# A change to a kernel

A Trainium2 kernel in Tile. Each change is traced through the code before it is run; then its result is given, and at the end why.

## The inputs

From the reference program:

~~~python
D_MODEL = 1024
BATCH = 1
SEQ = 1024
DEPTH = 1
D_MIX = D_MODEL
POOL_WIDTH = D_MIX // 4
POOL_WINDOWS = (2, 4, 8, 16)
N_POOL_GROUPS = len(POOL_WINDOWS)
POOL_GROUP_DIM = POOL_WIDTH // N_POOL_GROUPS
SSD_WIDTH = D_MIX - POOL_WIDTH
SSD_HEAD_DIM = 64
SSD_HEADS = SSD_WIDTH // SSD_HEAD_DIM
SSD_GROUPS = 4
SSD_HEADS_PER_GROUP = SSD_HEADS // SSD_GROUPS
SSD_STATE = 128
SSD_CONV = 4
SSD_CHUNK = 128
SSD_CONV_DIM = SSD_WIDTH + 2 * SSD_GROUPS * SSD_STATE
IN_PROJ_DIM = POOL_WIDTH + SSD_WIDTH + SSD_CONV_DIM + SSD_HEADS
N_EXPERT_GROUPS = 4
EXPERTS_PER_GROUP = 8
N_EXPERTS = N_EXPERT_GROUPS * EXPERTS_PER_GROUP
TOP_K = 2
EXPERT_FF = 512
MOE_BLOCK = 128
NORM_EPS = 1e-6
N_MIXERS = 4
HEAD_DIM = 64
N_Q_HEADS = D_MODEL // HEAD_DIM
N_KV_HEADS = 4
GQA_GROUP = N_Q_HEADS // N_KV_HEADS
ATTN_Q_DIM = N_Q_HEADS * HEAD_DIM
ATTN_KV_DIM = N_KV_HEADS * HEAD_DIM
ATTN_IN_DIM = ATTN_Q_DIM + 2 * ATTN_KV_DIM
SWA_WINDOW = 128
SWA_BLOCK = 128
MOBA_BLOCK = 256
def setup_inputs(seed=0):
    out = dict(first_inputs(seed))
    for name, value in second_inputs(seed + 1).items():
        if name != "x":
            out[name + "_2"] = value
    return out
def setup_inputs(seed=0):
    import zlib
    import numpy as np
    out = dict(_drawn_inputs(seed))
    spreads = {}
    factors = {'b_group': 6.06,
     'b_router': 4.984,
     'norm_mix_2': 5.799,
     'norm_ffn_2': 4.076,
     'swa_sinks_2': 31.464}
    for name, (base, spread) in spreads.items():
        noise = np.random.default_rng([zlib.crc32(name.encode()), seed]).standard_normal(out[name].shape)
        drawn = base * np.exp(spread * noise) if base else spread * noise
        out[name] = __import__('jax').numpy.asarray(drawn.astype(out[name].dtype))
    for name, factor in factors.items():
        out[name] = (out[name] * factor).astype(out[name].dtype)
    return out
~~~

## The kernel

This version passes the check below. Parts that the changes do not touch are left out, as marked.

~~~python
from collections import deque
from contextlib import ExitStack
import numpy as _np
import concourse.bacc as _bacc
import concourse.bass as bass
import concourse.tile as _tile
from concourse import mybir
from concourse.masks import make_identity
F32 = mybir.dt.float32
F32R = mybir.dt.float32r
BF16 = mybir.dt.bfloat16
I32 = mybir.dt.int32
# ... lines 13 to 19 left out
KC = 8
P = 128
# ... lines 22 to 26 left out
        self.k, self.slots, self.tiles = k, slots, {}
# ... lines 28 to 34 left out
class _K:
    def __init__(self, es, nc, tc, I, out, dump=None, stop=99):
        self.nc, self.tc, self.I, self.out = nc, tc, I, out
# ... lines 38 to 41 left out
        self.slab = ent(tc.tile_pool(name="slab", bufs=1))
        self.small = ent(tc.tile_pool(name="small", bufs=2))
        self.psum = ent(tc.tile_pool(name="psum", bufs=1, space=bass.MemoryType.PSUM))
        self.acc_i = 0
    def S(self, i, shape=(P, 1024), dt=F32):
        return self.slab.tile(list(shape), dt, name=f"s{i}")
# ... lines 48 to 53 left out
    def W1(self, name, shape, dt=F32):
        return self.small.tile(list(shape), dt, name=name, bufs=1)
    def bank(self, tag, shape=(P, 512), dt=F32):
        return self.psum.tile(list(shape), dt, name=tag)
    def acc(self, shape=(P, 512)):
        t = self.bank(f"a{self.acc_i % 3}", shape)
        self.acc_i += 1
        return t
    def constants(self):
        nc, I = self.nc, self.I
        cr = self.S(31, [8, P])
        nc.sync.dma_start(cr, I["c"].rearrange("a (b p) -> (a b) p", p=P))
        self.ident = self.C("ident", [P, P])
        make_identity(nc, self.ident)
        pc = self.bank("t0")
        nc.tensor.transpose(pc[:, :8], cr, self.ident[:8, :8])
        self.cs = self.C("cs", [P, 8])
        nc.scalar.activation(self.cs, pc[:, :8], AF.Silu)
        self.ones = self.C("ones", [P, P])
        nc.vector.memset(self.ones, 1.0)
        self.mhalf = self.C("mhalf", [P, 1])
        nc.vector.memset(self.mhalf, -0.5)
        jp = self.S(13, [P, P], I32)
        nc.gpsimd.iota(jp, pattern=[[1, P]], base=0, channel_multiplier=-1)
        self.tri = self.C("tri", [P, P])
        nc.vector.tensor_scalar(self.tri, jp, 0.0, None, op0=ALU.is_ge)
        st = self.S(11, [P, P])
        st2 = self.S(12, [P, P])
        rows = lambda name, n: I[name].flatten_outer_dims().rearrange("a (b p) -> (a b) p", p=P) \
            if len(I[name].shape) > 1 else I[name].rearrange("(b p) -> b p", p=P)
        q = []
        self.vecs = {}
        r = 0
        for name, n in (("b_ada", 48), ("conv_w", 56), ("conv_b", 14)):
            q.append((st[r:r + n], rows(name, n)))
            self.vecs[name] = (0, r)
            r += n
        n1 = r
        r = 0
        for name, n in (("ssd_norm_w", 6), ("pool_scale", 2), ("final_norm_w", 8),
                        ("norm_mix_2", 8), ("norm_ffn_2", 8)):
            q.append((st2[r:r + n], rows(name, n)))
            self.vecs[name] = (1, r)
            r += n
        n2 = r
        self.vec_rows = (st, n1, st2, n2)
        self.dtb = self.C("dtb", [P, 12])
        self.sel = self.C("sel", [P, 12])
        nc.vector.tensor_reduce(self.sel, self.ident.rearrange("p (g c) -> p c g", g=4)[:, 0:12], axis=AX.X, op=ALU.add)
        self.wdt = self.S(22, [P, KC, 32])
        nc.gpsimd.memset(self.wdt, 0.0)
        self.sums, self.rr = self.C("sums", [P, 8, 2]), self.C("rr", [P, 8])
        self.alog = self.C("alog", [P, 12])
        self.dsk = self.C("dsk", [P, 6])
        self.br = self.C("br", [P, 36])
        self.sink = self.C("sink", [P, 16])
        q.append((self.wdt[:, :, 0:12], I["w_in"].rearrange("a (k p) n -> (a p) k n", p=P)[:, :, 2816:2828]))
        q.append((self.dtb, _view(I["dt_bias"], 0, [[0, P], [1, 12]])))
        q.append((self.alog, _view(I["a_log"], 0, [[0, P], [1, 12]])))
        for h in range(2):
            q.append((self.dsk[64 * h:64 * h + 64], _view(I["d_skip"], h, [[0, 64], [2, 6]])))
        q.append((self.br[:, 0:4], _view(I["b_group"], 0, [[0, P], [1, 4]])))
        q.append((self.br[:, 4:36], _view(I["b_router"], 0, [[0, P], [1, 32]])))
        q.append((self.sink, _view(I["swa_sinks_2"], 0, [[0, P], [1, 16]])))
        self.little = q
    def vec_cols(self):
        nc = self.nc
        st, n1, st2, n2 = self.vec_rows
        pv = self.bank("t0")
        nc.tensor.transpose(pv[:, :n1], st[:n1], self.ident[:n1, :n1])
        nc.tensor.transpose(pv[:, 128:128 + n2], st2[:n2], self.ident[:n2, :n2])
        self.vc = self.C("vc", [P, 160])
        nc.vector.tensor_copy(self.vc[:, :n1], pv[:, :n1])
        nc.vector.tensor_copy(self.vc[:, 128:128 + n2], pv[:, 128:128 + n2])
        one = self.vcol("b_ada", 8, 8)
        nc.vector.tensor_scalar(one, one, 1.0, None, op0=ALU.add)
    def vcol(self, name, j, n=1):
        b, r = self.vecs[name]
        o = 128 * b + r + j
        return self.vc[:, o:o + n]
    def ada_first(self):
# ... lines 135 to 146 stand in the diff
                nc.sync.dma_start(raw, self.w_ada[:, k, part * 1024:(part + 1) * 1024])
                if self.little and (part, k) != (1, 7):
                    nc.sync.dma_start(*self.little.pop(0))
# ... lines 150 to 162 stand in the diff
        pm = self.bank("t1")
        for h in range(n):
            for j in range(8):
                nc.tensor.matmul(pm[:, h * 8 + j:h * 8 + j + 1], acc[h][:, j * P:(j + 1) * P],
                                 self.ones[:, 0:1], start=True, stop=True)
        o = part * 8
        nc.vector.tensor_add(self.modc[:, o:o + 8 * n], pm[:, :8 * n], self.vcol("b_ada", o, 8 * n))
        for h in range(n):
            if part + h in (1, 4):
                s = self.modc[:, o + 8 * h:o + 8 * h + 8]
                nc.vector.tensor_scalar(s, s, 1.0, None, op0=ALU.add)
    def ada_rest(self, part, ks):
        nc = self.nc
        if ks[0] == 0:
            self.ada_acc = self.S(40 + part % 2)
        for k in ks:
            raw = self.S((37, 38, 39, 42, 35, 36)[self.ada_i % 6])
            self.ada_i += 1
            nc.sync.dma_start(raw, self.w_ada[:, k, part * 1024:(part + 1) * 1024])
            if k == 0:
                nc.vector.tensor_scalar(self.ada_acc, raw, self.cs[:, 0:1], None, op0=ALU.mult)
            elif k == ks[0]:
                nc.vector.scalar_tensor_tensor(self.ada_acc, raw, self.cs[:, k:k + 1], self.ada_acc,
                                               op0=ALU.mult, op1=ALU.add)
            else:
                nc.scalar.activation(raw, raw, AF.Copy, scale=self.cs[:, k:k + 1])
                nc.gpsimd.tensor_add(self.ada_acc, self.ada_acc, raw)
        if ks[-1] == KC - 1:
            self.ada_due.append((self.ada_acc, part))
    def rstd(self, ss, out, n):
        self.nc.vector.tensor_scalar(out, ss, 1.0 / n, EPS, op0=ALU.mult, op1=ALU.add)
        self.nc.gpsimd.tensor_tensor(out, out, self.mhalf[:out.shape[0]].to_broadcast(list(out.shape)), op=ALU.pow)
    def h_transposed(self, xn, t0, scale, hi, lo, ks=range(KC)):
        nc = self.nc
        for k in ks:
            pt = self.acc()
            for i in range(4):
                nc.tensor.transpose(pt[:, i * P:(i + 1) * P], xn[i][:, k * P:(k + 1) * P], self.ident)
            a, b = hi(k, t0 // 4), lo(k, t0 // 4)
            nc.scalar.activation(a, pt, AF.Copy, scale=scale[:, k:k + 1])
            nc.vector.scalar_tensor_tensor(b, pt, scale[:, k:k + 1], a, op0=ALU.mult, op1=ALU.subtract)
    def w_load(self, w, col, m, ring):
        i = self.wi
        self.wi += 1
        raw = self.S(ring[0][i % len(ring[0])], [P, KC, m])
        self.nc.sync.dma_start(raw, w[:, :, col:col + m])
        return raw, m, ring[1][i % len(ring[1])], ring[2][i % len(ring[2])]
    def w_split(self, loaded):
        raw, m, h, l = loaded
        hi, lo = self.S(h, [P, KC, m], F32R), self.S(l, [P, KC, m], F32R)
        self.nc.scalar.activation(hi, raw, AF.Copy)
        self.nc.vector.tensor_sub(lo, raw, hi)
        return hi, lo
    def w_tile(self, w, col, m, ring):
        return self.w_split(self.w_load(w, col, m, ring))
    def proj_half(self, wt, m, hi, lo, h, evac):
        nc = self.nc
        wh, wl = wt
        ps = self.acc()
        for k in range(KC):
            for n, (a, b) in enumerate(((wh, hi), (wh, lo), (wl, hi))):
                nc.tensor.matmul(ps[:m], a[:, k, :], b(k, h),
                                 start=(k == 0 and n == 0), stop=(k == KC - 1 and n == 2))
        evac(h, ps)
    def proj_T(self, wt, m, hi, lo, evac):
        nc = self.nc
        wh, wl = wt
        ps = [self.acc(), self.acc()]
        for k in range(KC):
            for n, (a, b) in enumerate(((wh, hi), (wh, lo), (wl, hi))):
                for h in range(2):
                    nc.tensor.matmul(ps[h][:m], a[:, k, :], b(k, h),
                                     start=(k == 0 and n == 0), stop=(k == KC - 1 and n == 2))
        for h in range(2):
            evac(h, ps[h])
    def phase1(self):
        nc, I = self.nc, self.I
        self.wi = 0
        ring = ([16, 17], [18, 19], [20, 21])
        self.constants()
        self.modc = self.C("modc", [P, 48])
        self.w_ada = I["w_ada"].rearrange("a (k p) n -> (a p) k n", p=P)
        hi, lo = _Halves(self, (4, 5, 6, 7, 0, 1, 2, 3)), _Halves(self, (8, 9, 10, 11, 12, 13, 14, 15))
        sh1, sc1 = self.modc[:, 0:8], self.modc[:, 8:16]
        w_in = I["w_in"].rearrange("a (k p) n -> (a p) k n", p=P)
        dtb, alog, dsk = self.dtb, self.alog, self.dsk
        order = [(j, 1024 + j * P, P) for j in (0, 1, 2, 6, 7, 10, 11, 3, 4, 5, 8, 9, 12, 13)]
        order += [(f"u{j}", j * P, P) for j in range(2)] + [(f"z{j}", 256 + j * P, P) for j in range(3)]
        ready = {}
        def weights(name):
            while name not in ready or order:
                done = name in ready
                n, col, m = order.pop(0)
                ready[n] = self.w_tile(w_in, col, m, ring)
                if done:
                    break
            return ready.pop(name)
        xt, xT, rs = [], [self.S(23 + k) for k in range(8)], {}
        dtT = self.S(36)
        E = mybir.EngineType
        def load_x(t):
            xt.append(self.S((0, 1, 2, 3, 37, 38, 39, 40)[t]))
            nc.sync.dma_start(xt[t], I["x"][0, t * P:(t + 1) * P, :])
        def load_w():
            n, col, m = order.pop(0)
            return self.w_load(w_in, col, m, ring)
        def square(t):
            rs[t] = self.rr[:, t:t + 1]
            nc.vector.scalar_tensor_tensor(self.S(12 + t % 4), xt[t], 1.0, xt[t], op0=ALU.mult,
                                           op1=ALU.mult, accum_out=rs[t])
            self.rstd(rs[t], rs[t], D)
        def norm(t):
            nc.scalar.activation(xt[t], xt[t], AF.Copy, scale=rs[t])
        def turn(h, k, name):
            banks[h, k] = self.bank(name)
            for i in range(4):
                nc.tensor.transpose(banks[h, k][:, i * P:(i + 1) * P], xt[4 * h + i][:, k * P:(k + 1) * P], self.ident)
        def put(h, k):
# ... lines 281 to 287 stand in the diff
        def part_of(ps, wt, k, h):
            wh, wl = wt
            for n, (a, b) in enumerate(((wh, hi), (wh, lo), (wl, hi))):
# ... lines 291 to 296 stand in the diff
            nc.vector.memset(t_[:, 0:4], 0.0)
        cols = lambda j, h: cin[j][:, 4 + h * 512:4 + (h + 1) * 512]
        for t in range(4):
            load_x(t)
        with self.tc.manual_schedule(engines={E.PE, E.DVE, E.Activation, E.Pool}):
            for t in range(4):
# ... lines 303 to 331 stand in the diff
            ready[1] = self.w_split(wr[1])
            nc.scalar.activation(cols(0, 0), ps[0, 0], AF.Copy)
            names = ("t2", "t1", "a0", "a1", "a2", "r0", "t2", "t1")
            for k in range(6):
                turn(1, k, names[k])
            ps[1, 0] = self.bank("r1")
            for k in range(8):
                part_of(ps[1, 0], ready[1], k, 0)
            for k in range(8):
                put(1, k)
                if k < 2:
                    turn(1, 6 + k, names[6 + k])
                if k == 2:
                    nc.scalar.activation(cols(1, 0), ps[1, 0], AF.Copy)
                    ps[0, 1] = self.bank("a0")
                if k > 1:
                    part_of(ps[0, 1], ready[0], k - 2, 1)
            for k in (6, 7):
                part_of(ps[0, 1], ready[0], k, 1)
            evac_dt(1)
            nc.scalar.activation(cols(0, 1), ps[0, 1], AF.Copy)
            ps[1, 1] = self.bank("a1")
            for k in range(8):
                part_of(ps[1, 1], ready[1], k, 1)
            nc.scalar.activation(cols(1, 1), ps[1, 1], AF.Copy)
        pd = self.bank("t0")
        for c in range(8):
            nc.tensor.matmul(pd[:, c * 12:(c + 1) * 12], dtT[:, c * P:(c + 1) * P], self.sel, start=True, stop=True)
        xv = self.S(32, [P, 96])
        nc.vector.tensor_tensor(xv.rearrange("p (c h) -> p c h", h=12), pd[:, :96].rearrange("p (c h) -> p c h", h=12),
                                dtb[:, None, :].to_broadcast([P, 8, 12]), op=ALU.add)
        e = self.S(33, [P, 96])
        u = self.S(34, [P, 96])
        u2 = self.S(35, [P, 96])
        nc.vector.scalar_tensor_tensor(e, xv, -1.0, xv, op0=ALU.mult, op1=ALU.min)
        nc.scalar.activation(e, e, AF.Exp)
        nc.vector.tensor_scalar(u, e, 2.0, None, op0=ALU.add)
        nc.vector.reciprocal(u, u)
        nc.vector.tensor_mul(u, u, e)
        nc.vector.tensor_mul(u2, u, u)
        nc.vector.tensor_scalar(e, u2, 1.0 / 17, 1.0 / 15, op0=ALU.mult, op1=ALU.add)
        for n in (13, 11, 9, 7, 5, 3, 1):
            nc.vector.tensor_mul(e, e, u2)
            nc.vector.tensor_scalar(e, e, 1.0 / n, None, op0=ALU.add)
        nc.vector.tensor_mul(e, e, u)
        nc.vector.tensor_scalar(xv, xv, 0.0, None, op0=ALU.max)
        keep = self.S(22)
        dt = keep[:, 768:864].rearrange("p (c h) -> p c h", h=12)
        dtf = dt.rearrange("p c h -> p (c h)")
        nc.vector.scalar_tensor_tensor(dtf, e, 2.0, xv, op0=ALU.mult, op1=ALU.add)
        nc.scalar.activation(alog, alog, AF.Exp)
        dta = self.S(31, [P, 8, 12])
        nc.vector.scalar_tensor_tensor(dta, dt, -1.0, alog[:, None, :].to_broadcast([P, 8, 12]),
                                       op0=ALU.mult, op1=ALU.mult)
        dtaf = dta.rearrange("p c h -> p (c h)")
        pa = self.bank("t1")
        nc.tensor.matmul(pa[:, 0:96], self.tri, dtaf, start=True, stop=True)
        nc.tensor.matmul(pa[:, 128:224], self.ones, dtaf, start=True, stop=True)
        acs = keep[:, 864:960].rearrange("p (c h) -> p c h", h=12)
        dte = self.C("dte", [P, 8, 12])
        cdec = self.C("cdec", [P, 8, 12])
        nc.vector.tensor_copy(acs.rearrange("p c h -> p (c h)"), pa[:, 0:96])
        nc.vector.tensor_copy(cdec.rearrange("p c h -> p (c h)"), pa[:, 128:224])
        nc.vector.tensor_sub(dte, cdec, acs)
        nc.scalar.activation(dte, dte, AF.Exp)
        nc.scalar.activation(cdec, cdec, AF.Exp)
        xsT = [None] * 6
        BT = [None] * 4
        CT = [None] * 4
        slot_of = {}
        for j in range(6):
            slot_of[j] = 23 + j
        for j in range(4):
            slot_of[6 + j] = 29 + j
            slot_of[10 + j] = 33 + j
        self.ci = 0
        self.ada_due, self.ada_wait, self.ada_i = [], False, 0
        ada_plan = [(part, [0, 1, 2, 3]) if s == 0 else (part, [4, 5, 6, 7])
                    for part in (2, 3, 4, 5) for s in range(2)]
        def xbc(j):
            wt = weights(j) if j > 1 else None
            if len(self.ada_due) > 0 and self.ada_wait:
                a, part = self.ada_due.pop(0)
                self.ada_finish([a], part)
            self.ada_wait = len(self.ada_due) > 0
            if ada_plan:
                with ExitStack() as es:
                    if j == 0:
                        es.enter_context(self.tc.issue_after(self.hold.ins))
# ... lines 421 to 425 left out
            cw = lambda tap: self.vcol("conv_w", tap * 14 + j)
            def evac(h, ps):
                nc.scalar.activation(ci[:, 4 + h * 512:4 + (h + 1) * 512], ps, AF.Copy)
            if j > 1:
                self.proj_T(wt, P, hi, lo, evac)
            nc.vector.tensor_scalar(dst, ci[:, 4:1028], cw(3), self.vcol("conv_b", j),
# ... lines 432 to 438 left out
            elif j < 10:
# ... lines 440 to 444 left out
        def ssd(p, c):
            cs = slice(c * P, (c + 1) * P)
            hs = slice(6 * p, 6 * p + 6)
            pt = self.bank("t0")
# ... lines 449 to 456 left out
            pr = [self.bank("r0"), self.bank("r1")]
# ... lines 458 to 491 left out
            if c < 7:
                xcd = self.W1("xcd", [P, 6, 64])
                nc.gpsimd.tensor_tensor(xcd, xc, dte[:, c, hs, None].to_broadcast([P, 6, 64]), op=ALU.mult)
                pst = self.bank("t0")
# ... lines 496 to 514 left out
        def u_tile(j):
            wt = weights(f"u{j}")
            uT[j] = self.S(29 + j)
            self.proj_T(wt, P, hi, lo,
# ... lines 519 to 543 left out
        def pool_map(j, h):
            ps = self.acc()
            sl = slice(h * 512, h * 512 + 512)
            nc.tensor.matmul(ps, wp[j], uT[j][:, sl], start=True, stop=True)
            sc = self.vcol("pool_scale", j)
            nc.scalar.activation(hi(j, h), ps, AF.Copy, scale=sc)
            nc.vector.scalar_tensor_tensor(lo(j, h), ps, sc, hi(j, h), op0=ALU.mult, op1=ALU.subtract)
# ... lines 551 to 556 left out
        def group_norm(p, h):
# ... lines 558 to 569 left out
            for jj in (0, 2, 1):
                j = 3 * p + jj
                ps = self.acc()
# ... lines 573 to 575 left out
                nc.vector.scalar_tensor_tensor(yT[j][:, sl], yT[j][:, sl], self.vcol("ssd_norm_w", j), ps,
                                               op0=ALU.mult, op1=ALU.mult)
        def split_y(js, h):
            sl = slice(h * 512, h * 512 + 512)
            for j in js:
                nc.scalar.activation(hi(2 + j, h), yT[j][:, sl], AF.Copy)
                nc.vector.tensor_sub(lo(2 + j, h), yT[j][:, sl], hi(2 + j, h))
# ... lines 583 to 608 left out
        for j in range(3):
            self.proj_T(weights(f"z{j}"), P, hi, lo, z_evac(j))
# ... lines 611 to 614 left out
        ring = ([16, 17], [18, 19, 43], [20, 21, 44])
        self.wi = 0
        zw = [self.w_tile(w_in, 256 + j * P, P, ring) for j in (3, 4, 5)]
# ... lines 618 to 623 left out
        def z_half(j, h):
            self.proj_half(zw[j - 3], P, hi, lo, h, z_evac(j))
# ... lines 626 to 650 left out
        self.ychi, self.yclo = hi, lo
# ... lines 652 to 655 left out
    def bcast_into(self, dst, cols):
        nc = self.nc
        for h in range(2):
            ps = self.acc()
# ... lines 660 to 663 left out
    def w_rows(self, src, half, k, raw_slot, hi_slot, lo_slot):
        nc = self.nc
        raw = self.S(raw_slot)
        nc.sync.dma_start(raw, src)
        hi = self.S(hi_slot, dt=F32R)
        lo = self.S(lo_slot, dt=F32R)
        nc.scalar.activation(hi, raw, AF.Copy)
        nc.vector.tensor_sub(lo, raw, hi)
        return hi, lo
# ... lines 673 to 684 left out
    def phase2_weights(self):
        nc = self.nc
        def g1row(half):
            dst = self.W("m", [P, 512])
            ps = self.acc()
            for j in range(4):
                nc.tensor.transpose(ps[:, j * P:(j + 1) * P],
                                    self.modc[:, 16 + 4 * half + j:17 + 4 * half + j].to_broadcast([P, P]), self.ident)
# ... lines 693 to 696 left out
    def phase2(self):
        nc, I = self.nc, self.I
        V = nc.vector
        def tile_half(t, half, W, g):
            sl = slice(half * 512, half * 512 + 512)
            ps = self.acc()
# ... lines 703 to 734 left out
        with self.tc.manual_schedule(engines={E.DVE, E.Activation, E.Pool}):
# ... lines 736 to 748 left out
            mm(6, "t0")
# ... lines 750 to 764 left out
    def router_start(self):
        nc, I, tc = self.nc, self.I, self.tc
# ... lines 767 to 811 left out
        for last, add in self.STEPS:
# ... lines 813 to 824 left out
        self.sc2b = self.bcast_row(self.modc[:, 32:40], 37)
        self.sh2b = self.bcast_row(self.modc[:, 24:32], 38)
        wr = self.S(33, [P, KC, 36])
        nc.gpsimd.dma_start(wr[:, :, 0:4], I["w_group"].rearrange("a (k p) n -> (a p) k n", p=P))
        nc.gpsimd.dma_start(wr[:, :, 4:36], I["w_router"].rearrange("a (k p) n -> (a p) k n", p=P))
        self.lg = A("lg", [P, 8, 36])
        self.wr = A("wr", [P, KC, 36])
        V.tensor_tensor(self.wr, wr, self.modc[:, 32:40, None].to_broadcast([P, KC, 36]), op=ALU.mult)
        pl = self.bank("t0")
        for k in range(KC):
            nc.tensor.matmul(pl[:, 0:36], self.modc[:, 24 + k:25 + k].to_broadcast([P, P]), wr[:, k, :],
# ... lines 836 to 842 left out
    def logit_parts(self):
# ... lines 844 to 861 left out
        def mm(t, bank):
            pl[t] = self.bank(bank)
            for k in range(KC):
                nc.tensor.matmul(pl[t][:, 0:36], hT[t][:, k // 4, (k % 4) * P:(k % 4 + 1) * P], self.wr[:, k, :],
# ... lines 866 to 870 left out
    def logits(self, t):
# ... lines 872 to 877 left out
        mm(t, "t0")
# ... lines 879 to 893 left out
    def route(self, t0, t1):
# ... lines 895 to 899 left out
        n = t1 - t0
        ts_ = slice(t0, t1)
# ... lines 902 to 905 left out
        ix = A(f"ix{t0}", [P, n])
# ... lines 907 to 917 left out
        goh = A(f"goh{t0}", [P, n, 4])
        yield from top1(gl, 4, goh, self.gmx[:, ts_])
        V.tensor_scalar(goh, goh, -1.0, 1e30, op0=ALU.add, op1=ALU.mult)
        em = A(f"em{t0}", [P, n, 32])
# ... lines 922 to 927 left out
        if t0 == 0:
            self.pc, self.pk = self.bank("t1"), self.bank("t2")
            nc.tensor.matmul(self.pk[:, 0:256], onesb, zero, start=True, stop=False)
        for t in range(t0, t1):
            nc.tensor.matmul(self.pc[0:32, 0:32], onesb[:, 0:32], sb[:, t], start=(t == 0), stop=(t == 7))
        for t in range(t0, t1):
# ... lines 934 to 937 left out
    def dispatch(self):
# ... lines 939 to 972 left out
        rows = self.bank("t0")
# ... lines 974 to 986 left out
        at, ov = A("at", [P, 8, 32]), A("ov", [P, 8, 32])
        V.tensor_tensor(ov, rk, caprow, op=ALU.is_ge)
        V.tensor_tensor(at, rk, baserow, op=ALU.add)
        V.tensor_scalar(tl[:, 0:NTAIL], io[0:E_, 0:NTAIL], pi[0:E_, 0:1], None, op0=ALU.is_ge)
        nc.tensor.matmul(pi[0:1, 64:96], ioc[0:E_], poh, start=True, stop=True)
        nc.tensor.matmul(pi[0:1, 96:96 + NTAIL + 1], self.ones[0:E_, 0:1], tl, start=True, stop=True)
# ... lines 993 to 998 left out
        V.tensor_tensor(at, at, ov, op=ALU.add)
# ... lines 1000 to 1032 left out
        self.hold = V.tensor_scalar(self.toki, self.toki, 1, None, op0=ALU.logical_shift_right)
# ... lines 1034 to 1066 left out
    def gates(self):
# ... lines 1068 to 1096 left out
        for i, part in enumerate((gb, gl_)):
            V.tensor_tensor(gv[i], boh, part[:, :, None].to_broadcast([P, 16, NCOL]), op=ALU.mult)
        pg3 = self.bank("a2")
# ... lines 1100 to 1105 left out
        V.tensor_copy(self.gtp, parts_of(self.gt, self.bank("t0"))[:, 0:16])
# ... lines 1107 to 1114 left out
        for last, add in self.STEPS:
# ... lines 1116 to 1120 left out
    def phase4(self):
        nc, I = self.nc, self.I
# ... lines 1123 to 1126 left out
        self.bcast_into(self.g2b, self.modc[:, 40:48])
# ... lines 1128 to 1134 left out
        self.raws = tuple(range(4, 14)) + (30, 26, 38, 34, 18, 19, 0, 1, 2, 3, 20, 21, 43, 44, 17)
        self.yring = (41, 42, 22)
        PAIRS = (("a0", "a1"), ("a2", "t0"), ("t1", "t2"))
# ... lines 1138 to 1145 left out
        def raw_weights(src, i=None):
# ... lines 1147 to 1151 left out
            if self.rawi == self.AHEAD + 1 and self.hold:
                self.tc.add_manual_dep(load.ins, self.hold.ins.name,
# ... lines 1154 to 1156 left out
        def weights(src):
# ... lines 1158 to 1161 left out
            lo = self.S(27 + i, dt=F32R)
            with ExitStack() as es:
                if self.spi <= 3:
                    es.enter_context(self.tc.issue_after(self.hold.ins))
                    es.enter_context(self.tc.issue_after(self.hold_act.ins))
                nc.scalar.activation(hi, raw, AF.Copy)
                V.tensor_sub(lo, raw, hi)
            return hi, lo
# ... lines 1170 to 1294 left out
        for pi, p in enumerate(order):
# ... lines 1296 to 1311 left out
            if p == 0:
                with self.tc.issue_after(self.hold.ins):
# ... lines 1314 to 1324 left out
        self.xring, self.aring, self.raws = ((33,), (35,)), (14, 15), tuple(range(14))
# ... lines 1326 to 1353 left out
    def phase5(self):
        nc, I = self.nc, self.I
# ... lines 1356 to 1358 left out
        ring = ([16, 39], [34, 36, 41], [38, 31, 42])
        fm = self.C("fm", [P, 8])
        G.tensor_mul(fm, self.vcol("norm_mix_2", 0, 8), self.vcol("final_norm_w", 0, 8))
# ... lines 1362 to 1366 left out
        qw = self.qw + [self.w_tile(w, 2 * P, P, ring)]
        hi, lo = _Halves(self, (0, 1, 2, 3, 4, 5, 6, 7)), _Halves(self, (8, 9, 10, 11, 12, 13, 14, 15))
# ... lines 1369 to 1374 left out
        def turn(t, ks, banks):
            for k in ks:
                nc.tensor.transpose(banks[k][:, (t % 4) * P:(t % 4 + 1) * P], x[t][:, k * P:(k + 1) * P], self.ident)
        def split(h, k, banks):
            a, b = hi(k, h), lo(k, h)
            nc.scalar.activation(a, banks[k], AF.Copy, scale=fm[:, k:k + 1])
            V.scalar_tensor_tensor(b, banks[k], fm[:, k:k + 1], a, op0=ALU.mult, op1=ALU.subtract)
        def square(t, src, i):
            junk = self.W("hraw", [P, 1024], BF16)
            nc.scalar.activation(junk, src[t], AF.Square, accum_out=sums[:, t, i:i + 1])
# ... lines 1385 to 1392 left out
        def root_row(h):
            pt = self.bank("t0")
# ... lines 1395 to 1407 left out
        with self.tc.manual_schedule(engines={E.DVE, E.Activation, E.Pool}):
            b0 = [self.acc() for _ in range(3)] + [self.bank(n) for n in ("t0", "t1", "t2", "r0", "r1")]
            for t in range(4):
                turn(t, range(8), b0)
                scaled(t, G if t == 1 else V)
                square(t, x, 0)
                if t != 1:
                    square(t, z, 1)
                if t == 2:
                    square(1, z, 1)
# ... lines 1418 to 1422 left out
            self.proj_half(qw[0], P, hi, lo, 0, q_evac(0))
            b1 = [self.bank(n) for n in ("t1", "t2", "r0", "r1")]
            for t in range(4, 8):
                turn(t, range(4), b1)
                scaled(t, G if t in (4, 6) else V)
                square(t, x, 0)
            self.proj_half(qw[1], P, hi, lo, 0, q_evac(1))
            b1.append(self.bank("t0"))
            for t in range(4, 8):
                turn(t, [4], b1)
            for k in range(5):
                split(1, k, b1)
            self.proj_half(qw[2], P, hi, lo, 0, q_evac(2))
            b1 += [self.bank(n) for n in ("t1", "t2", "r0")]
            for t in range(4, 8):
                turn(t, range(5, 8), b1)
            for k in range(5, 8):
                split(1, k, b1)
            for t in range(4, 8):
                square(t, z, 1)
            root(1)
            root_row(1)
            for j in range(3):
                self.proj_half(qw[j], P, hi, lo, 1, q_evac(j))
            first_block_out(0)
            first_block_out(1)
        for j in range(3, 8):
            if j > 3:
                qT[j] = self.S(19 + j)
            self.proj_T(self.w_tile(w, j * P, P, ring), P, hi, lo, q_evac(j))
        kd = [self.S(i) for i in (27, 28, 29, 30)]
        for j in range(2):
# ... lines 1455 to 1460 left out
            self.proj_T(self.w_tile(w, 1024 + j * P, P, ring), P, hi, lo, evac)
# ... lines 1462 to 1489 left out
        SB = (("a0", "a1"), ("r0", "r1"))
        def v_proj(t):
            if t % 4 == 0:
                vs[t // 4] = self.S((32, 41)[t // 4], [P, 4, 256])
            ps = self.bank("t1" if t in (1, 3) else "a2")
            for k in range(8):
                wh, wl = wv[k // 4]
                for n, (a, b) in enumerate(((hi, wh), (hi, wl), (lo, wh))):
# ... lines 1498 to 1524 left out
        def share(idx):
# ... lines 1526 to 1536 left out
        def turn(idx):
            out = []
            s_ = sc.pop(idx)
            for kt in range(2 if idx >= 4 else 1):
                pt = self.bank(f"t{kt}", [P, 4, P])
                for i in range(4):
                    nc.tensor.transpose(pt[:, (i % 2) * 2 + i // 2, :], s_[:, i, kt * P:(kt + 1) * P], self.ident)
                pT = self.W(("m", "hraw")[kt], [P, 4, P])
                if kt == 0:
                    nc.scalar.activation(pT, pt, AF.Copy)
                else:
                    V.tensor_copy(pT, pt)
                out.append(pT)
            return out
        def values(idx, pTs):
# ... lines 1552 to 1554 left out
            po = self.bank((("a2", "t2") if b else ("t1", "t2"))[idx % 2], [P, 2, P])
# ... lines 1556 to 1564 left out
        with self.tc.manual_schedule(engines={E.PE, E.DVE, E.Activation, E.Pool}):
            low = None
            for it in range(32 + LAG):
                done = it - LAG
                if done >= 0:
                    pT = turn(done)
                if it < 32:
                    scores(it)
                if 0 < it < 33:
                    share(it - 1)
# ... lines 1575 to 1598 left out
    def phase6(self):
        nc, I = self.nc, self.I
# ... lines 1601 to 1607 left out
        nf = self.vcol("norm_ffn_2", 0, 8)
# ... lines 1609 to 1611 left out
        bfree = deque(("a0", "a1", "a2", "t0", "t1", "t2", "r0", "r1"))
        held = {}
# ... lines 1614 to 1619 left out
        def bank():
            tag = bfree.popleft()
            return tag, self.bank(tag)
# ... lines 1623 to 1763 left out
        def fetch():
# ... lines 1765 to 1767 left out
            hi, lo = get((n, "h", j), dt=F32R), get((n, "l", j), dt=F32R)
            A.activation(hi, raw, AF.Copy)
            V.tensor_sub(lo, raw, hi)
            put("raw")
            ad[n, j] = hi, lo
# ... lines 1773 to 1887 left out
def _build(nc, tc, I, out, dump=None, stop=99):
# ... lines 1889 to 1905 left out
    I = {n: nc.dram_tensor(n, a.shape, mybir.dt.from_np(a.dtype), kind="ExternalInput").ap() for n, a in arrays.items()}
# ... lines 1907 to 1913 left out
_NAMES = ("x", "c", "w_ada", "b_ada", "w_in", "w_pool", "pool_scale", "conv_w", "conv_b", "dt_bias", "a_log",
# ... lines 1915 to 1917 left out
~~~

## The check

Each version is built for the chip and then run in the instruction-level simulator with its race detector on. The run must end, and the outputs must be finite and agree with the reference within bounds. A version can fail by a data race, a semaphore race, a deadlock, NaN or inf, wrong values, a read of memory that it has not written, or a refusal by the build. The simulator fills memory that was never written with NaN and refuses most reads of bytes that still belong to an earlier tile. Tile gives a tile its slot at its first write; tiles of one tag take their slots in the order in which the code first writes them, while other ready work may be reordered; a deadlock over slots is found when the kernel is built.

## Change 1, to the kernel above

~~~diff
--- before.py
+++ after.py
@@ -135,12 +135,11 @@
         nc, I = self.nc, self.I
         acc = [self.S(42), self.S(41)]
         ring = (31, 32, 33, 34, 35, 36, 37, 38, 39, 40)
-        def columns(part):
+        def columns(part, m, c, start):
             o = 8 * part
             for j in range(8):
-                nc.tensor.matmul(pm[:, o + j:o + j + 1], acc[part][:, j * P:(j + 1) * P], self.ones[:, 0:1],
-                                 start=True, stop=True)
-            nc.vector.tensor_add(self.modc[:, o:o + 8], pm[:, o:o + 8], self.vcol("b_ada", o, 8))
+                nc.tensor.matmul(pm[part][:, j:j + 1], m[:, j * P:(j + 1) * P], c, start=start, stop=not start)
+        pm = [self.bank(n) for n in ("t0", "a2")]
         for part in range(2):
             for k in range(8):
                 raw = self.S(ring[(8 * part + k) % 10])
@@ -150,13 +149,14 @@
                 c = self.cs[:, k:k + 1]
                 if k == 0:
                     nc.vector.tensor_scalar(acc[part], raw, c, None, op0=ALU.mult)
+                elif k < 7:
+                    nc.vector.scalar_tensor_tensor(acc[part], raw, c, acc[part], op0=ALU.mult, op1=ALU.add)
                 else:
-                    nc.vector.scalar_tensor_tensor(acc[part], raw, c, acc[part], op0=ALU.mult, op1=ALU.add)
+                    columns(part, acc[part], self.ones[:, 0:1], True)
+                    columns(part, raw, c, False)
                 if (part, k) == (1, 4):
                     self.vec_cols()
-                    pm = self.bank("t0")
-                    columns(0)
-        columns(1)
+        return pm
     def ada_finish(self, acc, part):
         nc = self.nc
         n = len(acc)
@@ -281,7 +281,7 @@
             raw, g = xT[k][:, h * 512:h * 512 + 512], 32 * (k % 4)
             nc.scalar.activation(raw, banks[h, k], AF.Identity, scale=sc1[:, k:k + 1], bias=sh1[:, k:k + 1])
             nc.vector.tensor_copy(hi(k, h), raw)
-            self.hold = (nc.gpsimd if k in (1, 4) else nc.vector).tensor_sub(lo(k, h), raw, hi(k, h))
+            self.hold = (nc.gpsimd if k in LOWS else nc.vector).tensor_sub(lo(k, h), raw, hi(k, h))
             if k == 0:
                 banks[h] = self.bank("t0")
             nc.tensor.matmul(banks[h][g:g + 32], self.wdt[:, k], raw, start=(k < 4), stop=(k >= 4))
@@ -291,6 +291,7 @@
                 nc.tensor.matmul(ps, a[:, k, :], b(k, h), start=(k == 0 and n == 0), stop=(k == KC - 1 and n == 2))
         def evac_dt(h):
             self.hold_act = nc.scalar.activation(dtT[:, h * 512:h * 512 + 512], banks[h], AF.Copy)
+        LOWS = ()
         banks = {}
         cin = [self.S(43 + i, [P, 1028]) for i in range(2)]
         for t_ in cin:
@@ -303,29 +304,35 @@
                 square(t)
                 norm(t)
             names = ("r0", "r1", "t2", "t1", "a0", "a1", "a2", "r0")
-            for k in range(7):
+            for k in range(6):
                 turn(0, k, names[k])
-            self.ada_first()
+            pm = self.ada_first()
             wr = [load_w()]
             for t in range(4, 8):
                 load_x(t)
             wr.append(load_w())
             while self.little:
                 nc.sync.dma_start(*self.little.pop(0))
+            square(4)
+            square(5)
+            for part in range(2):
+                nc.vector.tensor_add(self.modc[:, 8 * part:8 * part + 8], pm[part][:, 0:8],
+                                     self.vcol("b_ada", 8 * part, 8))
             put(0, 0)
             ready[0] = self.w_split(wr[0])
+            turn(0, 6, "a2")
+            turn(0, 7, "r0")
             ps = {}
             for k in range(8):
                 if k:
                     put(0, k)
-                if k == 0:
-                    turn(0, 7, "r0")
                 if k == 1:
                     ps[0, 0] = self.bank("r1")
                 if k:
                     part_of(ps[0, 0], ready[0], k - 1, 0)
-                if k in (1, 3, 5, 7):
-                    square(4 + k // 2)
+                if k in (1, 3):
+                    square(6 + k // 2)
+                if k in (1, 2, 4, 6):
                     norm(4 + k // 2)
             part_of(ps[0, 0], ready[0], 7, 0)
             evac_dt(0)
~~~

### Trace

1. The hunks, in order.
- Hunk 1: `columns` takes `(part, m, c, start)` and writes `pm[part][:, j:j + 1]`. The `tensor_add` into `modc` leaves. `pm` becomes two PSUM tiles, tags "t0" and "a2", named at the top of `ada_first`.
- Hunk 2: at k = 7 the VectorE accumulate is replaced by two `columns` calls, `acc` against `ones` with `start=True`, then `raw` against `c` with `start=False`. `vec_cols()` stays at (1, 4). `pm` is returned.
- Hunk 3: the `tensor_sub` in `put` picks GpSimd for `k in LOWS`.
- Hunk 4: `LOWS = ()`.
- Hunk 5: `turn(0, k)` runs for k = 0..5 only. `square(4)`, `square(5)` and the two `modc` adds follow the loads. `turn(0, 6, "a2")` and `turn(0, 7, "r0")` follow `put(0, 0)` and `w_split`. `square` and `norm` for t = 4..7 are re-spaced.

2. Tiles of tag "t0" (pool `psum`, `bufs=1`, so one slot, one bank). The `tile()` order is now `pc`, `pm[0]`, `pv` in `vec_cols`, `banks[0]` in `put`. Slots go by first write: `pc` in `constants`, `pm[0]` at (part, k) = (0, 7), `pv` at (1, 4), `banks[0]` at `put(0, 0)`. Before the change `pv` was written first and `pm` was named after `vec_cols()`. The order of those two is now reversed.

3. Who reads `pm[0]`? Only `nc.vector.tensor_add(self.modc[:, 8 * part:8 * part + 8], pm[part][:, 0:8], self.vcol("b_ada", 8 * part, 8))` at part = 0. The slot of "t0" is released after this add.

4. What does that add need? `vcol("b_ada", 0, 8)` has b = 0, r = 0, so o = 0 and it is `self.vc[:, 0:8]`. Those bytes are written by `nc.vector.tensor_copy(self.vc[:, :n1], pv[:, :n1])` with n1 = 48 + 56 + 14 = 118. That copy reads `pv`, written by `nc.tensor.transpose(pv[:, :n1], st[:n1], ...)`.

5. Can `pv` get a slot? `pv = self.bank("t0")` and its first write comes at (1, 4), after the matmuls of `columns(0, ...)` at (0, 7). Tiles of one tag are first written in code order, so `pm[0]` holds the one slot when the transpose asks. The chain is:
- the transpose into `pv` needs "t0" released by `pm[0]`;
- the release needs the `tensor_add` into `modc[:, 0:8]`;
- the add needs `vc[:, 0:8]`;
- `vc[:, 0:8]` needs the copy out of `pv`, which needs the transpose.

This is a closed cycle of data and slot dependencies. It does not rest on engine order.

6. Does any printed line break the cycle? `bank` calls `self.psum.tile(list(shape), dt, name=tag)` with no `bufs` override, and the pool is `tc.tile_pool(name="psum", bufs=1, ...)`. A second slot would also have no room: the tags a0, a1, a2, t0, t1, t2, r0, r1 are 8 tiles of [128, 512] fp32, 2 KiB per partition each, filling the 8 banks. `vec_cols` is called once in the diff, at (1, 4), so no earlier write of `vc` exists. The `little` loads that fill `st` only delay the transpose further. Reordering cannot help, since `pv` cannot be written ahead of `pm[0]`. This deadlock over slots is found at build.

7. Tag "a2". `pm[1]` is first written at (1, 7), with no earlier "a2" tile, because `turn(0, 6, ...)` has moved. Its reader is the add at part = 1, which comes in code before `turn(0, 6, "a2")`. `put(0, 6)` reads that bank later, and `turn(1, 4, "a2")` follows it. The order on this tag is sound, though the add at part = 1 reads `vc[:, 8:16]` and so hangs behind step 5.

8. Accumulation flags in `columns`, were the build to proceed. The first call issues j = 0..7 with `start=True` into columns 0..7 of one bank, each over 128 partitions. The Trainium skill, page "PSUM — Partial Sum Buffer", states that a matmul with the first flag clears the written-bits of the whole 2 KiB bank on the quadrants it writes, and that a later matmul without it overwrites where the bit is clear. The Trainium skill, page "TensorE: Matmul & The Clock Gate", states that matmuls start and end in program order.
- j = 0 clears the bank and sets column 0.
- j = 1 clears it and sets column 1.
- j = 7 leaves only column 7 set.

The second call, with `start=False`, overwrites columns 0..6 with the k = 7 term alone and adds correctly only in column 7. Seven of eight columns of `sh1` and `sc1` lose the terms k = 0..6. That is a second fault, met only at run time.

9. Operands of the new matmul. `m[:, j * P:(j + 1) * P]` is [128, 128] fp32 in SBUF and `c = self.cs[:, 7:8]` is [128, 1] fp32 in SBUF, the same shape as `ones[:, 0:1]`. The output is [128, 1] fp32 in PSUM. The sum over partitions of `raw * c` is the intended k = 7 term. `raw` is written by its DMA and `cs` by the Silu in `constants`. All legal. The add takes one PSUM input and one SBUF input, which VectorE allows.

10. Slab slots. `raw` uses `ring[(8 * part + k) % 10]`: (0, 7) is slot 38, (1, 6) is `ring[4]` = 35, (1, 7) is `ring[5]` = 36. `xt[5]` also uses slot 38 and is loaded after `ada_first`; it needs the matmuls of (0, 7), which need `acc[0]`, `cs` and "t0" after `pc`. `dtT = self.S(36)` is first written in `evac_dt(0)`, after the matmuls of (1, 7) in code. `xt[4]`, `xt[6]`, `xt[7]` take 37, 39, 40 after (0, 6), (1, 0), (1, 1). No further cycle appears here.

11. `square` and `norm`. `square(4)` and `square(5)` run before the loop. k = 1 gives `square(6 + 0)` and `norm(4)`, k = 2 gives `norm(5)`, k = 3 gives `square(7)`, k = 4 gives `norm(6)`, k = 6 gives `norm(7)`. Each t is squared once, then normed once. The scratch `S(12 + t % 4)` for t = 4 is slot 12, shared with `st2`, whose reader is the second transpose in `vec_cols`, earlier in code; `square(4)` is thus stuck behind step 5 as well. `lo(k, h)` on slots 12..15 is first written after `square(7)` at k = 3; the body of `_Halves` is left out.

12. `turn(0, 7, "r0")` follows `put(0, 0)`, whose activation is the reader of `banks[0, 0]` on "r0", so the slot is free in order. `LOWS` is bound before `put` first runs, and VectorE takes every `tensor_sub`, on SBUF operands that all start at partition 0.

13. Weighing. Two faults are certain: the slot cycle on "t0" (steps 2 to 6) and the cleared written-bits (step 8). The cycle holds on every schedule and is met when the kernel is built, before any matmul runs. The forecast is a deadlock: `pv` waits for the slot of `pm[0]`, whose only reader waits for data from `pv`.

Verdict before the run: it deadlocks (chance of passing: 2 in 100).

### Result

The version deadlocked.

~~~text
DeadlockException: Deadlock detected!
Tile s16_665 (needed by I-666, InstDMACopy from kernel.py::208) is waiting for a slot of tag 's16' (without tag= or offset=, a tile's tag is its name) of pool 'slab' (bufs=1); all of that tag's slots are held by s16_277.
Tile s17_671 (needed by I-672, InstDMACopy from kernel.py::208) is waiting for a slot of tag 's17' (without tag= or offset=, a tile's tag is its name) of pool 'slab' (bufs=1); all of that tag's slots are held by s17_287.
Tile s37_623 (needed by I-624, InstDMACopy from kernel.py::181) is waiting for a slot of tag 's37' (without tag= or offset=, a tile's tag is its name) of pool 'slab' (bufs=1); all of that tag's slots are held by s37_279.
Tile s39_630 (needed by I-631, InstDMACopy from kernel.py::181) is waiting for a slot of tag 's39' (without tag= or offset=, a tile's tag is its name) of pool 'slab' (bufs=1); all of that tag's slots are held by s39_283.
Tile s42_681 (needed by I-682, InstDMACopy from kernel.py::181) is waiting for a slot of tag 's42' (without tag= or offset=, a tile's tag is its name) of pool 'slab' (bufs=1); all of that tag's slots are held by s42_634.
Tile t0_244 (needed by I-245, InstMatmult from kernel.py::123) is waiting for a slot of tag 't0' (without tag= or offset=, a tile's tag is its name) of pool 'psum' (bufs=1); all of that tag's slots are held by t0_175.
Tile s38_626 (needed by I-627, InstDMACopy from kernel.py::181) is waiting for a slot of tag 's38' (without tag= or offset=, a tile's tag is its name) of pool 'slab' (bufs=1); all of that tag's slots are held by s38_281.
If the tiles on a line above must be live at the same time, raise bufs= for their tag or give some of them another tag.
  line 1915, in kernel: with _tile.TileContext(nc, schedule_with_timeline_sim=True) as tc:
~~~

## Trying a fix

Steps 2 to 6 found this: `t0_244`, needed by the `InstMatmult` at line 123, is `pv`, and the holder `t0_175` is `pm[0]`. The s16, s17, s37, s38, s39 and s42 lines queue behind it. The flag fault of step 8 needs mending too.

~~~diff
--- before.py
+++ after.py
@@ -136,9 +136,10 @@
         acc = [self.S(42), self.S(41)]
         ring = (31, 32, 33, 34, 35, 36, 37, 38, 39, 40)
-        def columns(part, m, c, start):
-            o = 8 * part
+        def columns(part, raw, c):
             for j in range(8):
-                nc.tensor.matmul(pm[part][:, j:j + 1], m[:, j * P:(j + 1) * P], c, start=start, stop=not start)
-        pm = [self.bank(n) for n in ("t0", "a2")]
+                for m, v, first in ((acc[part], self.ones[:, 0:1], True), (raw, c, False)):
+                    nc.tensor.matmul(pm[part][:, j:j + 1], m[:, j * P:(j + 1) * P], v, start=first, stop=not first)
+        both = self.bank("a2")
+        pm = [both[:, 0:8], both[:, 8:16]]
         for part in range(2):
             for k in range(8):
@@ -153,6 +154,5 @@
                     nc.vector.scalar_tensor_tensor(acc[part], raw, c, acc[part], op0=ALU.mult, op1=ALU.add)
                 else:
-                    columns(part, acc[part], self.ones[:, 0:1], True)
-                    columns(part, raw, c, False)
+                    columns(part, raw, c)
                 if (part, k) == (1, 4):
                     self.vec_cols()
~~~

`pv` finds "t0" free, since both parts now stand in columns 0..7 and 8..15 of one "a2" tile, released by the two adds before `turn(0, 6, "a2")`. Each column's two matmuls are adjacent, so its bit is still set when the second adds; later starts clear bits, not data. The risks are another slot or queue-order cycle among the moved `square` and `turn` calls, and left-out lines. The printed order shows none, so passing is likely. Chance of passing: 86 in 100.

The patched version passed the check.

The run, in the simulator and not on a chip, confirms that the build no longer deadlocks and that the values agree with the reference. The two mends ran together, so the matmul reorder is not proven alone to be needed. The patch cures the fault and gives up the separate bank for part 0. By the printed order, moving `pv` to "a2" would also break the cycle, since `pm[1]` comes there later; this was not run, and the reorder would still be wanted.

## Why change 1 failed

Tiles of one tag are first written in code order, and by `bufs=1` in the pool `psum` the tag "t0" has one slot. So no tile of that tag may depend, for its last read, on data that passes through a later one. Before the change `pm = self.bank("t0")` stood after `self.vec_cols()`, so `pv` came first and its copies freed the slot.

On a chip. The build stops while the instructions are being ordered, so no program exists and nothing reaches a chip.

The trace in hindsight. Step 5 decided it, with step 6 closing the exits; the message confirms the wait on "t0". The slots of step 10 and the 118 rows of step 4 hold on recount.

Step 11 left the body of `_Halves` open and said so. Step 8, the cleared written-bits, was never run: the failing build stopped first, and the patched version had already mended it.

To carry over. When a change moves the first write or the last read of a tile in a `bufs=1` tag, list that tag's tiles in first-write order and check that no tile's last reader needs data that passes through a later tile of the same tag. A new data dependency between such tiles calls for the same check, and a tag with more slots can deadlock in the same way once every slot is held by a tile that waits like this.
